# A change to a kernel

A Trainium2 kernel in raw Bass. Each change is traced through the code before it is run; then its result is given, and at the end why.

## The inputs

From the reference program:

~~~python
D_MODEL = 1024
BATCH = 1
SEQ = 1024
DEPTH = 1
DEC_BATCH = 8
DEC_SEQ = 1
PAST_LEN = 8192
PAGE_SIZE = 128
D_POOL = D_MODEL // 2
D_MLSTM = D_MODEL - D_POOL
POOL_WINDOWS = (2, 4, 8, 16)
POOL_GROUPS = len(POOL_WINDOWS)
POOL_GC = D_POOL // POOL_GROUPS
POOL_BUF = max(POOL_WINDOWS) - 1
NH = 4
DH = D_MLSTM // NH
MLSTM_CHUNK = 64
D_FF = 4 * D_MODEL
IN_DIM = D_POOL + 4 * D_MLSTM + 2 * NH
ALPHA = (2.0 * DEPTH) ** 0.25
BETA = (8.0 * DEPTH) ** -0.25
LN_EPS = 1e-5
kernel_name = "hymba_pool_mlstm_deepnorm_step"
_drawn_inputs = setup_inputs
def setup_inputs(seed: int = 0) -> dict:
    key = jax.random.key(seed)
    ks = jax.random.split(key, 24)
    nrm = jax.random.normal
    f32 = jnp.float32
    x_prompt = nrm(ks[0], (BATCH, SEQ, D_MODEL), f32)
    x_sample = nrm(ks[1], (DEC_BATCH, DEC_SEQ, D_MODEL), f32)
    state_pool = nrm(ks[2], (DEPTH, DEC_BATCH, POOL_BUF, D_POOL), f32)
    state_C = 0.5 * nrm(ks[3], (DEPTH, DEC_BATCH, NH, DH, DH), f32)
    state_n = 0.5 * nrm(ks[4], (DEPTH, DEC_BATCH, NH, DH), f32)
    state_m = nrm(ks[5], (DEPTH, DEC_BATCH, NH), f32)
    w_in = nrm(ks[6], (DEPTH, D_MODEL, IN_DIM), f32) * D_MODEL ** -0.5
    i_bias = 0.1 * nrm(ks[7], (DEPTH, NH), f32)
    f_bias = jnp.broadcast_to(jnp.linspace(3.0, 6.0, NH, dtype=f32), (DEPTH, NH)) + 0.1 * nrm(ks[8], (DEPTH, NH), f32)
    b_gate = jnp.concatenate([i_bias, f_bias], axis=-1)
    w_pool = nrm(ks[9], (DEPTH, POOL_GROUPS, POOL_GC, POOL_GC), f32) * POOL_GC ** -0.5
    pool_scale = 1.0 + 0.02 * nrm(ks[10], (DEPTH, D_POOL), f32)
    w_out = nrm(ks[11], (DEPTH, D_MODEL, D_MODEL), f32) * (D_MODEL ** -0.5) * BETA
    ln1_g = 1.0 + 0.02 * nrm(ks[12], (DEPTH, D_MODEL), f32)
    ln1_b = 0.02 * nrm(ks[13], (DEPTH, D_MODEL), f32)
    w_ff1 = nrm(ks[14], (DEPTH, D_MODEL, D_FF), f32) * D_MODEL ** -0.5
    b_ff1 = 0.02 * nrm(ks[15], (DEPTH, D_FF), f32)
    w_ff2 = nrm(ks[16], (DEPTH, D_FF, D_MODEL), f32) * (D_FF ** -0.5) * BETA
    b_ff2 = 0.02 * nrm(ks[17], (DEPTH, D_MODEL), f32)
    ln2_g = 1.0 + 0.02 * nrm(ks[18], (DEPTH, D_MODEL), f32)
    ln2_b = 0.02 * nrm(ks[19], (DEPTH, D_MODEL), f32)
    return {"x_prompt": x_prompt, "x_sample": x_sample,
            "state_pool": state_pool, "state_C": state_C, "state_n": state_n, "state_m": state_m,
            "w_in": w_in, "b_gate": b_gate, "w_pool": w_pool, "pool_scale": pool_scale,
            "w_out": w_out, "ln1_g": ln1_g, "ln1_b": ln1_b, "w_ff1": w_ff1, "b_ff1": b_ff1,
            "w_ff2": w_ff2, "b_ff2": b_ff2, "ln2_g": ln2_g, "ln2_b": ln2_b}
def setup_inputs(seed=0):
    import zlib
    import numpy as np
    out = dict(_drawn_inputs(seed))
    spreads = {}
    factors = {'pool_scale': 21.752,
     'ln1_g': 2.777,
     'b_ff1': 4.704,
     'b_ff2': 18.593,
     'ln2_g': 8.333,
     'ln2_b': 8.223,
     'ln1_b': 6.832}
    for name, (base, spread) in spreads.items():
        noise = np.random.default_rng([zlib.crc32(name.encode()), seed]).standard_normal(out[name].shape)
        drawn = base * np.exp(spread * noise) if base else spread * noise
        out[name] = jnp.asarray(drawn.astype(out[name].dtype))
    for name, factor in factors.items():
        out[name] = (out[name] * factor).astype(out[name].dtype)
    return out
~~~

## The kernel

This version passes the check below. Parts that the changes do not touch are left out, as marked.

~~~python
from contextlib import ExitStack
import concourse.bass as bass
from concourse import mybir
F32, F32R = mybir.dt.float32, mybir.dt.float32r
ACT = mybir.ActivationFunctionType
ALU = mybir.AluOpType
AX = mybir.AxisListType
P = 128
SEQ, NS = 1024, 8
D = 1024
KC = D // P
NT = SEQ + NS
NBLK = 3
BLK = NT // NBLK
NH, DH = 4, 128
WINDOWS = (2, 4, 8, 16)
NBUF = max(WINDOWS) - 1
NCH = SEQ // P
DFF = 4 * D
FG = 512
NG = DFF // FG
UW = 256
ALPHA = 2.0 ** 0.25
EPS = 1e-5
TILES = [(BLK * b + P * j, min(P, BLK - P * j)) for b in range(NBLK) for j in range(3)]
PROJ = [("A", 0), ("B", 0), ("A", 1), ("B", 1), ("A", 2), ("B", 2), ("A", 3), ("B", 3), ("U", 1), ("U", 0)]
U_OUT = 1 + len(PROJ)
U_FFN = U_OUT + NBLK * (D // UW)
N_GATE = NBLK
N_PROJ = N_GATE + 6 * len(PROJ)
N_OUT = N_PROJ + NBLK * KC
GATE_ROWS = 36
PAIRS = NCH // 2
def build_layer(nc, a):
    ctx = ExitStack()
    with ctx:
# ... lines 37 to 44 left out
        XROW = NT * 4
# ... lines 46 to 51 left out
        XH = at("x_hi", [P, KC, NT], o_xh, F32R)
        XL = at("x_lo", [P, KC, NT], o_xl, F32R)
        Y = at("y_acc", [P, KC, NT], o_r1)
        RAW = at("w_raw", [P, 2, KC * UW], o_raw)
        WH = at("w_hi", [P, 2, KC * UW], o_wh, F32R)
        WL = at("w_lo", [P, 2, KC * UW], o_wl, F32R)
# ... lines 58 to 60 left out
        HH = at("h_hi", [P, FG // P, NT], o_r2, F32R)
        HL = at("h_lo", [P, FG // P, NT], o_r2 + 4 * XROW, F32R)
        XNAT = at("x_nat_all", [P, len(TILES), D], o_r1)
# ... lines 64 to 67 left out
        RC = row("gate_rows", 0)
# ... lines 69 to 76 left out
        ONES = put("ones", [P, P])
        CST = put("const_T", [P, 92])
        BC = put("bc_cols", [P, 4, NH, NS])
        COLS = put("gate_cols", [P, NCH, 4, NH])
        SM = put("sample_qkv", [P, 3, NH, NS])
        ST = put("sample_tmp", [P, 10, NH, NS])
        US = put("u_last", [P, 4, NBUF + NS])
        NO = put("n_out", [P, 36])
        WSUM = put("win_state", [P, 4, NS])
        SMALL = put("small", [P, 64])
        INV = put("inv_count", [P, 16])
        TAIL = SMALL[:, 49:64]
        LNT = put("ln_stats", [P, 2, 20])
        o_lay = cur[0]
        E = put("decay", [P, 2, P])
        PT = put("probs", [P, 2, P])
        KW = put("k_weighted", [P, 2, P])
        QI = put("q_inter", [P, 2, P])
        HN = put("h_nat", [P, 2, P])
        VA = put("v_aug", [P, 2, DH + 1])
        CA = put("state_ring", [P, 3, DH + 1])
# ... lines 98 to 100 left out
        RBL = put("rows_lo", [P, NT], F32R)
        SEL = put("select", [P, 2, NH, P], F32R)
# ... lines 103 to 107 left out
        RT = at("relu", [P, 2, BLK], o_lay + 4096)
        SQ = at("relu_sq", [P, 2, BLK], o_lay + 4096 + 2 * BLK * 4)
        assert R["relu_sq"] <= o_xn
        XN = at("x_nat", [P, 2, D], o_xn)
        RS = at("res_nat", [P, 2, D], o_xn + 8192)
        GB = at("ln2_gb", [P, 2, D], o_xn)
        OUT = [at("out0", [P, D], o_xn + 8192), at("out1", [P, D], o_xn + 12288), at("out2", [P, D], o_lay)]
        UN = at("u_nat", [P, 4 * P], o_xn)
        NN = at("n_nat", [P, P], o_xn + 2048)
        bank = [ctx.enter_context(nc.psum_tensor(f"bank{i}", [P, 512], F32)) for i in range(8)]
        B_, S_, T_, D_, N_ = bank[3:8]
        def sem(name):
            return ctx.enter_context(nc.semaphore(name))
        raw_in = [sem("raw_in0"), sem("raw_in1")]
        hi_done, lo_done = sem("hi_done"), sem("lo_done")
        gemm_done, gemm_read = sem("gemm_done"), sem("gemm_read")
        x_in = [sem(f"x_in{b}") for b in range(NBLK)]
        small_in, bias_in, consts = sem("small_in"), sem("bias_in"), sem("consts")
        xT_ready, x_hi, x_lo = sem("xT_ready"), sem("x_hi_done"), sem("x_lo_done")
        stT_ready, stT_read = sem("stT_ready"), sem("stT_read")
        act_row, dve_row = sem("act_row"), sem("dve_row")
        colT, colT_read = sem("colT"), sem("colT_read")
# ... lines 130 to 134 left out
        C_ready, den_ready, r_ready, y_ready = sem("C_ready"), sem("den_ready"), sem("r_ready"), sem("y_ready")
        ncol_ready, state_out = sem("ncol_ready"), sem("state_out")
        c_in, prod_ready, smp_num = sem("c_in"), sem("prod_ready"), sem("smp_num")
        smp, smp_y, smp_n = sem("smp_step"), sem("smp_y"), sem("smp_n")
        kvs_T, kvs_read, vm_ready, outer_ready = sem("kvs_T"), sem("kvs_read"), sem("vm_ready"), sem("outer_ready")
        C_new, c_out = sem("C_new"), sem("c_out")
        win_step, pooled, mixed, mixed_read = sem("win_step"), sem("pooled"), sem("mixed"), sem("mixed_read")
        nat_T, nat_read, nat_out, outs = sem("nat_T"), sem("nat_read"), sem("nat_out"), sem("outs")
        cat_hi, cat_lo = sem("cat_hi"), sem("cat_lo")
        xn_in = [sem("xn_in0"), sem("xn_in1")]
        mixT_ready, res_done, ln_dve, ln_sqrt, ln_norm = (
            sem("mixT_ready"), sem("res_done"), sem("ln_dve"), sem("ln_sqrt"), sem("ln_norm"))
        nT_ready, xv_ready, x1_hi, x1_lo, x1_acc = (
# ... lines 148 to 154 stand in the diff
        block = ctx.enter_context(nc.Block())
        def wslot(t, s):
            return t[:, s % 2, :].rearrange("p (k n) -> p k n", k=KC)
        def wslot2(t, s):
            return t[:, s % 2, :].rearrange("p (k n) -> p k n", k=FG // P)
        def gslot(t):
            return t[:, 0, 0:KC * GATE_ROWS].rearrange("p (k n) -> p k n", k=KC)
        def blk(b):
            return slice(BLK * b, BLK * (b + 1))
# ... lines 164 to 167 left out
        G1, B1, B2, PS, BF = 0, 8, 16, 24, 28
        n0T = CST[:, 60:92].rearrange("p (b h) -> p h b", h=NH)
        pr, sa = slice(0, SEQ), slice(SEQ, NT)
        raw_count = [0, 0]
        RAW_AT = []
        for u in range(U_FFN):
            raw_count[u % 2] += 32 if 1 <= u <= 8 else 16
# ... lines 175 to 180 stand in the diff
            t0, n = TILES[t]
            np_ = min(n, SEQ - t0)
            parts = [(tile[0:np_, :], dram_p[0, t0:t0 + np_, :])]
            if np_ < n:
                parts.append((tile[np_:n, :], dram_s[:, 0, :]))
# ... lines 186 to 190 left out
        def arrived(t, n_slots):
            return 16 * (t // n_slots + 1 + (t == len(TILES) - 1))
        def pair(p):
            h, j = p // PAIRS, p % PAIRS
            return h, j, slice(2 * P * j, 2 * P * (j + 1))
        def gap_pair(u, i):
            gap = 6 * (u - 3) + i
            return (gap % 3, gap // 3) if gap >= 0 else (None, None)
# ... lines 199 to 204 stand in the diff
                token_dma(sp, XNAT[0:TILES[t][1], t, :], a["x_prompt"], a["x_sample"], t, True, x_in[0])
            with nc.allow_non_contiguous_dma(reason="eight gate columns"):
                sp.dma_start(wslot(RAW, 0)[:, :, 0:2 * NH], w_in_v[:, :, 2560:2568]).then_inc(raw_in[0], 16)
            for t in range(3, len(TILES)):
                token_dma(sp, XNAT[0:TILES[t][1], t, :], a["x_prompt"], a["x_sample"], t, True, x_in[t // 3])
            for u in range(1, U_OUT):
                kind, j = PROJ[u - 1]
                if u >= 2:
                    sp.wait_ge(lo_done, u - 1)
                slot = wslot(RAW, u)
                if kind == "U":
                    sp.dma_start(slot, w_in_v[:, :, UW * j:UW * (j + 1)]).then_inc(raw_in[u % 2], 16)
# ... lines 217 to 250 left out
        def _(pool):
# ... lines 252 to 311 left out
            for t in range(len(TILES)):
                for x in ((0, 1) if t == 0 else (t + 1,)):
                    if x < len(TILES):
                        if x >= 2:
                            pool.wait_ge(res_done, x - 1)
                        token_dma(pool, XN[0:TILES[x][1], x % 2, :], a["x_prompt"], a["x_sample"], x, True, xn_in[x % 2])
# ... lines 318 to 320 left out
                if t % 3 == 2:
                    x1_hi_part(pool, t)
            pool.wait_ge(res_done, len(TILES))
            for i, name in enumerate(("ln2_g", "ln2_b")):
# ... lines 325 to 331 stand in the diff
            pool.wait_ge(state_out, 16 * NH)
        @block.scalar
        def _(act):
            A = nc.scalar.activation
            r = 0
            for name, n in (("ln1_g", 8), ("ln1_b", 8), ("b_ff2", 8), ("pool_scale", 4), ("b_ff1", 32)):
# ... lines 338 to 342 left out
            with nc.allow_non_contiguous_dma(reason="a few words"):
                act.dma_start(SMALL[0:NH, 0:1], a["b_gate"][0:1, 0:NH].rearrange("a h -> h a")).then_inc(bias_in, 16)
                act.dma_start(SMALL[0:NH, 1:2], a["b_gate"][0:1, NH:2 * NH].rearrange("a h -> h a")).then_inc(bias_in, 16)
                act.dma_start(SMALL[0:NH, 8:16], a["state_m"][0].rearrange("b h -> h b")).then_inc(bias_in, 16)
            def split_hi(u):
                act.wait_ge(raw_in[u % 2], RAW_AT[u])
                if u >= 2:
                    act.wait_ge(gemm_done, outputs_to(u - 2))
                if u == 0:
                    act.wait_ge(dve_row, ROW_PAD)
                    A(gslot(WH)[:, :, 0:NH], wslot(RAW, 0)[:, :, 0:NH], ACT.Copy)
                    A(gslot(WH)[:, :, 32:32 + NH], wslot(RAW, 0)[:, :, NH:2 * NH], ACT.Copy).then_inc(hi_done, 1)
                else:
                    A(WH[:, u % 2, :], RAW[:, u % 2, :], ACT.Copy).then_inc(hi_done, 1)
# ... lines 357 to 407 left out
            def decay_and_v(p):
# ... lines 409 to 412 left out
                for i in range(2):
                    A(E[:, i, :], B_[:, P * i:P * (i + 1)], ACT.Exp,
                      bias=COLS[:, 2 * j + i, 0, h:h + 1]).then_inc(E_ready, 1)
# ... lines 416 to 426 left out
            for u in range(1, U_OUT):
                split_hi(u + 1)
# ... lines 429 to 431 left out
                for i in range(6):
                    evac(u, i)
                    part, p = gap_pair(u, i)
                    if part == 0:
# ... lines 436 to 456 stand in the diff
                act.wait_ge(ln_dve, 4 * t + 2)
                A(LNT[0:n, q, 15:16], LNT[0:n, q, 14:15], ACT.Sqrt).then_inc(ln_sqrt, 1)
            def x1_T(t):
                n = TILES[t][1]
                act.wait_ge(nT_ready, t + 1)
                if t:
                    act.wait_ge(x1_acc, t)
                else:
                    act.wait_ge(vm_ready, 8)
                    act.wait_ge(outer_ready, 8)
                for f in range(KC):
                    A(XV[:, f, 0:n], (T_, D_)[f // 4][:, P * (f % 4):P * (f % 4) + n], ACT.Identity,
# ... lines 469 to 476 stand in the diff
                    A(UN[0:NBUF + NS, :], B_[0:NBUF + NS, :], ACT.Copy).then_inc(nat_read, 1)
                    act.wait_ge(kvs_T, 1)
# ... lines 479 to 526 stand in the diff
                A(LNT[0:n, q, 15:16], LNT[0:n, q, 14:15], ACT.Sqrt).then_inc(l2_sqrt, 1)
                act.wait_ge(l2_dve, 4 * t + 4)
                if t >= 3:
                    act.wait_ge(out_done[t % 3], 16 * (t // 3))
                for half in range(2):
                    A(OUT[t % 3][0:n, 512 * half:512 * (half + 1)], bank[(6, 0)[q] + half][0:n, :], ACT.Identity,
                      bias=LNT[0:n, q, 17:18], scale=LNT[0:n, q, 16:17]).then_inc(l2_norm, 1)
        @block.vector
        def _(dve):
            V = nc.vector
            stt = V.scalar_tensor_tensor
            def split_lo(u):
                dve.wait_ge(hi_done, u + 1)
                if u == 0:
                    raw, hi, lo = wslot(RAW, 0), gslot(WH).bitcast(F32), gslot(WL)
                    V.tensor_tensor(lo[:, :, 0:NH], raw[:, :, 0:NH], hi[:, :, 0:NH], ALU.subtract)
                    V.tensor_tensor(lo[:, :, 32:32 + NH], raw[:, :, NH:2 * NH], hi[:, :, 32:32 + NH],
                                    ALU.subtract).then_inc(lo_done, 1)
                else:
                    V.tensor_tensor(WL[:, u % 2, :], RAW[:, u % 2, :], WH[:, u % 2, :].bitcast(F32),
                                    ALU.subtract).then_inc(lo_done, 1)
# ... lines 548 to 699 left out
            for u in range(1, U_OUT):
# ... lines 701 to 705 left out
                if u == 9:
                    dve.wait_ge(smp_kept, 3 * NH)
                    V.tensor_tensor(ST[:, 0, :, :], q_s, k_s, ALU.mult)
                    step(V.tensor_tensor(ST[:, 2, :, :], q_s, iw_s, ALU.mult))
                    V.tensor_tensor(ST[:, 1, :, :], n0T, ST[:, 2, :, :], ALU.mult).then_inc(prod_ready, 1)
                    V.memset(TA[:, 0:8], 0.0)
                    win(V.memset(TB[:, 0:8], 0.0))
                for i in range(6):
                    part, p = gap_pair(u, i)
                    if part is not None:
                        (att1, att2, att3)[part](p)
# ... lines 717 to 728 stand in the diff
            V.tensor_tensor(Y[:, 4:8, sa], Y[:, 4:8, sa], num, ALU.mult).then_inc(smp_y, 1)
            V.tensor_tensor(ST[:, 0, :, :], k_s, dw_s, ALU.mult)
            V.tensor_tensor(ST[:, 8, :, :], v_s, dw_s, ALU.mult).then_inc(smp_n, 1)
# ... lines 732 to 741 stand in the diff
                    dve.wait_ge(outer_ready, i - 1)
                V.tensor_tensor(VM[0:32, i % 2, :, :], KVN[0:32, 1:2, :].to_broadcast([32, 4, P]),
                                IDN[0:32, 4 * i:4 * i + 4].rearrange("p (a o) -> p a o", o=1).to_broadcast([32, 4, P]),
                                ALU.mult).then_inc(vm_ready, 1)
            def new_C(i):
                dve.wait_ge(outer_ready, i + 1)
                for x in range(4):
                    h, s = (4 * i + x) // NS, (4 * i + x) % NS
                    stt(C0[:, h, s, :], C0[:, h, s, :], BC[:, 1, h, s:s + 1], (B_, N_)[i % 2][:, P * x:P * (x + 1)],
                        ALU.mult, ALU.add).then_inc(C_new, 1)
# ... lines 752 to 763 left out
            def ln1_a(t):
                n, q = TILES[t][1], t % 2
                dve.wait_ge(xn_in[q], arrived(t, 2))
                dve.wait_ge(mixT_ready, t + 1)
                if t >= 2:
                    dve.wait_ge(nT_ready, t - 1)
                for half in range(2):
                    cs = slice(512 * half, 512 * (half + 1))
                    last = stt(RS[0:n, q, cs], XN[0:n, q, cs], ALPHA, (B_, S_)[half][0:n, :], ALU.mult, ALU.add)
                last.then_inc(res_done, 1)
                dve.wait_ge(res_done, t + 1)
                layer_norm_numbers(RS[0:n, q, 0:512], RS[0:n, q, 512:1024], t, ln_dve, ln_aggr, ln_sqrt)
            def ln1_b(t):
                t0, n = TILES[t]
                dve.wait_ge(x1_hi, t + 1)
                V.tensor_tensor(XL[:, :, t0:t0 + n], XV[:, :, 0:n], XH[:, :, t0:t0 + n].bitcast(F32),
                                ALU.subtract).then_inc(x1_lo, 1)
                stt(Y[:, :, t0:t0 + n], XV[:, :, 0:n], ALPHA, CST[:, B2:B2 + 8].rearrange("p (k o) -> p k o", o=1)
# ... lines 782 to 792 stand in the diff
                    if j < 3:
# ... lines 794 to 849 stand in the diff
                return nc.tensor.matmul(out, lhsT, rhs, start=start, stop=stop, skip_group_check=True)
# ... lines 851 to 888 stand in the diff
                    pe.wait_ge(P_ready, p)
                    if p >= 2:
                        pe.wait_ge(y_ready, p - 1)
                    for i in range(2):
                        last = tr(S_[:, 256 + P * i:256 + P * (i + 1)], HN[:, i, :])
                    if p == NPAIR:
                        last.then_inc(s_ready, 1)
# ... lines 896 to 898 left out
                h, j, cs = pair(p)
                kT, qT, vT = QKV[h % 2][:, 1, :], QKV[h % 2][:, 0, :], QKV[h % 2][:, 2, :]
                for g in range(2):
                    mm(B_[:, 256 * g:256 * (g + 1)], SEL[:, g, h, :], RBH[:, cs], True, False)
                    last = mm(B_[:, 256 * g:256 * (g + 1)], SEL[:, g, h, :], RBL[:, cs], False, True)
                last.then_inc(bc_ready, 1)
                for i in range(2):
                    c = slice(P * (2 * j + i), P * (2 * j + i + 1))
                    last = mm(S_[:, P * i:P * (i + 1)], kT[:, c], qT[:, c])
# ... lines 908 to 913 left out
            def att2(p):
# ... lines 915 to 917 left out
                for i in range(2):
                    last = mm(D_[:, 129 * i:129 * (i + 1)], KW[:, i, :], VA[:, i, :])
                last.then_inc(dC_ready, 1)
            def att3(p):
# ... lines 922 to 927 left out
                for i in range(2):
                    c = 2 * j + i
                    out = N_[:, 129 * i:129 * (i + 1)]
                    last = mm(out, PT[:, i, :], VA[:, i, :], True, c == 0)
                    if c:
                        last = mm(out, QI[:, i, :], CA[:, c % 3, :], False, True)
                if p >= NPAIR - NH:
                    s = p - (NPAIR - NH)
                    if s == 0:
                        pe.wait_ge(c_in, 16 * NH)
                        pe.wait_ge(prod_ready, 1)
                        mm(N_[:, 300:364], ONES[:, :], ST[:, 0:2, :, :].rearrange("p a h b -> p (a h b)"))
                    for b in range(NS):
                        last = mm(N_[:, 264 + b:265 + b], C0[:, s, b, :], ST[:, 2, s, b:b + 1])
# ... lines 942 to 955 stand in the diff
                for i in range(6):
# ... lines 957 to 962 stand in the diff
            att1(NPAIR)
            for i, g in enumerate((3, 2, 1, 0)):
                pe.wait_ge(pooled, i + 1)
                for b in range(NBLK):
                    if i == 0:
                        pe.wait_ge(gemm_read, N_PROJ - 2 + b)
                    else:
                        pe.wait_ge(mixed_read, 3 * (i - 1) + b + 1)
                    mm(bank[b][:, 0:BLK], WP[:, g, :], Y[:, g, blk(b)]).then_inc(mixed, 1)
            def outer(i):
                pe.wait_ge(vm_ready, i + 1)
                if i >= 2:
                    pe.wait_ge(C_new, 4 * (i - 1))
                mm((B_, N_)[i % 2][:, :], KVN[0:32, 0, :],
                   VM[0:32, i % 2, :, :].rearrange("p a n -> p (a n)")).then_inc(outer_ready, 1)
            def mix_T(t):
                t0, n = TILES[t]
                pe.wait_ge(gemm_read, N_PROJ + KC * (t // 3 + 1))
                if t:
                    pe.wait_ge(res_done, t)
                else:
                    pe.wait_ge(C_new, 32)
                for f in range(KC):
                    last = tr((B_, S_)[f // 4][0:n, P * (f % 4):P * (f % 4 + 1)], Y[:, f, t0:t0 + n])
                last.then_inc(mixT_ready, 1)
            def norm_T(t):
                t0, n = TILES[t]
                pe.wait_ge(ln_norm, t + 1)
                if t:
                    pe.wait_ge(xv_ready, KC * t)
                for f in range(KC):
                    last = tr((T_, D_)[f // 4][:, P * (f % 4):P * (f % 4) + n], RS[0:n, t % 2, P * f:P * (f + 1)])
                last.then_inc(nT_ready, 1)
# ... lines 996 to 1006 stand in the diff
                                last = tr(B_[0:NBUF + NS, P * g:P * (g + 1)], US[:, g, :])
                            last.then_inc(nat_T, 1)
                            pe.wait_ge(smp_n, 2)
                            pe.wait_ge(ncol_ready, NH)
# ... lines 1011 to 1065 stand in the diff
def kernel(**inputs):
    import numpy as _np
    import concourse.bacc as _bacc
    from concourse import mybir as _mybir
# ... lines 1070 to 1081 left out
~~~

## The check

Each version is built for the chip and then run in the instruction-level simulator with its race detector on. The run must end, and the outputs must be finite and agree with the reference within bounds. A version can fail by a data race, a semaphore race, a deadlock, NaN or inf, wrong values, a read of memory that it has not written, or a refusal by the build. The simulator fills memory that was never written with NaN and refuses most reads of bytes that still belong to an earlier tile. The race detector takes semaphore waits and drains, with what follows from them, as order. Queue order serves between TensorE's matmuls and transposes, except in the row-tile case below; on another engine it does not order a compute instruction's write after an earlier compute instruction's read, whatever the distance. It also counts as data races, when nothing orders them, two engines on one PSUM bank and 32-partition quadrant, reads included; two matmuls from different row tiles of one tiling mode into one bank and quadrant; and two Pool instructions in which different Q7 cores both read or both write the same 16 partitions, the cores being counted from each operand's start partition. A wait on an engine's compute instruction covers its earlier compute instructions. Most reads of SBUF or PSUM bytes last written under another tensor's name are refused, padding included.

## Change 1, to the kernel above

~~~diff
--- before.py
+++ after.py
@@ -148,7 +148,7 @@
             sem("nT_ready"), sem("xv_ready"), sem("x1_hi"), sem("x1_lo"), sem("x1_acc"))
         bf_ready, sq_done, h_hi, h_lo = sem("bf_ready"), sem("sq_done"), sem("h_hi"), sem("h_lo")
         down_done, down_read = sem("down_done"), sem("down_read")
-        ln_aggr, l2_aggr = sem("ln_aggr"), sem("l2_aggr")
+        ln_aggr, l2_aggr, l2_pool = sem("ln_aggr"), sem("l2_aggr"), sem("l2_pool")
         gb_in, l2_T, l2_dve, l2_sqrt, l2_norm, l2_g, l2_b = (
             sem("gb_in"), sem("l2_T"), sem("l2_dve"), sem("l2_sqrt"), sem("l2_norm"), sem("l2_g"), sem("l2_b"))
         out_done = [sem(f"out_done{i}") for i in range(3)]
@@ -175,6 +175,7 @@
             RAW_AT.append(raw_count[u % 2])
         def outputs_to(u):
             return N_GATE + 6 * u if u < U_OUT else N_PROJ + 2 * (u - U_OUT + 1)
+        RAW_AT.append(raw_count[U_FFN % 2] + 16)
         def ffn_raw(i):
             return raw_count[(U_FFN + i) % 2] + 16 * (i // 2 + 1)
         def token_dma(eng, tile, dram_p, dram_s, t, to_sbuf, s):
@@ -199,6 +200,8 @@
         UCH = {(9, 0): 3, (9, 1): 2, (10, 0): 1, (10, 1): 0}
         ROW_PAD, ROW_INV, ROW_M, ROW_NEGM, ROW_Z, ROW_A, ROW_W, ROW_LO, ROW_RX = 1, 2, 6, 7, 8, 9, 10, 11, 12
         NPAIR = NH * PAIRS
+        LN1_LAST = {1: ((0, 7),), 2: ((1, 6),), 3: ((0, 8),), 4: ((1, 7),), 6: ((1, 8),)}
+        LN2_EARLY = {9: 0, 11: 1, 13: 2, 17: 3, 19: 4, 21: 5}
         @block.sync
         def _(sp):
             for t in range(3):
@@ -325,7 +328,12 @@
                 pool.dma_start(GB[:, i, :], a[name][0:1, :].to_broadcast([P, D])).then_inc(gb_in, 16)
             pool.wait_ge(gb_in, 32)
             for t, (t0, n) in enumerate(TILES):
-                pool.wait_ge(l2_g, t + 1)
+                if t < 6:
+                    pool.wait_ge(l2_norm, 2 * t + 2)
+                    G.tensor_tensor(OUT[t % 3][0:n, :], OUT[t % 3][0:n, :], GB[0:n, 0, :], ALU.mult).then_inc(l2_pool, 1)
+                    pool.wait_ge(l2_pool, t + 1)
+                else:
+                    pool.wait_ge(l2_g, t - 5)
                 G.tensor_tensor(OUT[t % 3][0:n, :], OUT[t % 3][0:n, :], GB[0:n, 1, :], ALU.add).then_inc(l2_b, 1)
             pool.wait_ge(outs, 16 * 3)
             pool.wait_ge(c_out, 16 * NH)
@@ -436,21 +444,31 @@
                         decay_and_v(p)
                     elif part == 2:
                         divide(p)
+            def cat_hi_part(b, heads):
+                ks = slice(4, 8) if heads else slice(0, 4)
+                if heads and b == 0:
+                    act.wait_ge(y_ready, NPAIR)
+                if heads and b == NBLK - 1:
+                    act.wait_ge(smp_y, 1)
+                if not heads:
+                    act.wait_ge(mixed_read, 10 + b)
+                A(XH[:, ks, blk(b)], Y[:, ks, blk(b)], ACT.Copy).then_inc(cat_hi, 1)
             for i, g in enumerate((3, 2, 1, 0)):
+                if i == 2:
+                    cat_hi_part(0, True)
                 for b in range(NBLK):
                     act.wait_ge(mixed, 3 * i + b + 1)
                     A(Y[:, g, blk(b)], bank[b][:, 0:BLK], ACT.Copy, scale=CST[:, PS + g:PS + g + 1]).then_inc(mixed_read, 1)
-            act.wait_ge(mixed_read, 12)
-            act.wait_ge(y_ready, NPAIR)
-            act.wait_ge(smp_y, 1)
-            for b in range(NBLK):
-                A(XH[:, :, blk(b)], Y[:, :, blk(b)], ACT.Copy).then_inc(cat_hi, 1)
+            cat_hi_part(0, False)
+            for b in (1, 2):
+                cat_hi_part(b, True)
+                cat_hi_part(b, False)
             def mix_evac(u, f):
                 b, j = (u - U_OUT) // 4, (u - U_OUT) % 4
                 n = N_PROJ + 2 * (u - U_OUT) + f
                 act.wait_ge(gemm_done, n + 1)
                 if f == 0 and j == 0:
-                    act.wait_ge(cat_lo, b + 1)
+                    act.wait_ge(cat_lo, 2 * b + 2)
                 A(Y[:, 2 * j + f, blk(b)], bank[n % 3][:, 0:BLK], ACT.Copy).then_inc(gemm_read, 1)
             def ln1_sqrt(t):
                 n, q = TILES[t][1], t % 2
@@ -469,8 +487,7 @@
                       scale=CST[:, G1 + f:G1 + f + 1], bias=CST[:, B1 + f:B1 + f + 1]).then_inc(xv_ready, 1)
             for u in range(U_OUT, U_FFN):
                 b, j = (u - U_OUT) // 4, (u - U_OUT) % 4
-                if u + 1 < U_FFN:
-                    split_hi(u + 1)
+                split_hi(u + 1)
                 mix_evac(u, 0)
                 if u == U_OUT:
                     act.wait_ge(nat_T, 1)
@@ -479,48 +496,50 @@
                     A(KVN[0:32, :, :], T_[0:32, 0:256].rearrange("p (i n) -> p i n", i=2), ACT.Copy).then_inc(kvs_read, 1)
                     act.wait_ge(nat_T, 2)
                     A(NN[0:36, :], D_[0:36, 0:P], ACT.Copy).then_inc(nat_read, 1)
-                if b:
-                    t = 3 * (b - 1) + j
-                    if j < 3:
-                        ln1_sqrt(t)
-                    if j >= 1:
-                        x1_T(t - 1)
+                if b and j < 3:
+                    ln1_sqrt(3 * (b - 1) + j)
                 mix_evac(u, 1)
-            for t in range(6, 9):
-                ln1_sqrt(t)
-                if t > 6:
-                    x1_T(t - 1)
-            x1_T(8)
+                if b and j >= 1:
+                    x1_T(3 * (b - 1) + j - 1)
+            def ffn_hi(g, i):
+                s = U_FFN + i
+                act.wait_ge(raw_in[s % 2], g * 32 + ffn_raw(i))
+                if i < 2:
+                    act.wait_ge(down_done, g * 24 + (20, 24)[i])
+                else:
+                    act.wait_ge(gemm_done, g * 12 + (N_OUT + (10, 12)[i - 2]))
+                A(WH[:, s % 2, :], RAW[:, s % 2, :], ACT.Copy).then_inc(hi_done, 1)
+            def hidden(g, i):
+                n, c = N_OUT + i, i % 4
+                act.wait_ge(gemm_done, g * 12 + (n + 1))
+                act.wait_ge(h_hi, g * 12 + (i + 1))
+                A(RT[:, i % 2, :], bank[n % 3][:, 0:BLK], ACT.Relu,
+                  bias=SMALL[:, 4 + c:5 + c]).then_inc(gemm_read, 1)
+                act.wait_ge(gemm_read, g * 12 + (n + 1))
+                act.wait_ge(h_lo, g * 12 + (i + 1))
+                A(SQ[:, i % 2, :], RT[:, i % 2, :], ACT.Square).then_inc(sq_done, 1)
+            def mlp_step(g, between=None, last=False):
+                A(SMALL[:, 4:8], CST[:, bass.ds(g * 4 + BF, 4)], ACT.Copy).then_inc(bf_ready, 1)
+                ffn_hi(g, 1)
+                act.wait_ge(bf_ready, g + 1)
+                for i in range(12):
+                    if i == 10:
+                        ffn_hi(g, 2)
+                    hidden(g, i)
+                    if between:
+                        between(i)
+                ffn_hi(g, 3)
+                if not last:
+                    ffn_hi(g + 1, 0)
+            def last_ln1(i):
+                for kind, t in LN1_LAST.get(i, ()):
+                    (ln1_sqrt, x1_T)[kind](t)
             act.wait_ge(state_out, 16 * NH)
-            with act.Fori(0, NG) as g:
-                def ffn_hi(i):
-                    s = U_FFN + i
-                    act.wait_ge(raw_in[s % 2], g * 32 + ffn_raw(i))
-                    if i < 2:
-                        act.wait_ge(down_done, g * 24 + 12 * (i + 1))
-                    else:
-                        act.wait_ge(gemm_done, g * 12 + (N_OUT + 6 * (i - 1)))
-                    A(WH[:, s % 2, :], RAW[:, s % 2, :], ACT.Copy).then_inc(hi_done, 1)
-                def hidden(i):
-                    n = N_OUT + i
-                    c = 2 * (i // 6) + i % 2
-                    act.wait_ge(gemm_done, g * 12 + (n + 1))
-                    act.wait_ge(h_hi, g * 12 + (i + 1))
-                    A(RT[:, i % 2, :], bank[n % 3][:, 0:BLK], ACT.Relu,
-                      bias=SMALL[:, 4 + c:5 + c]).then_inc(gemm_read, 1)
-                    act.wait_ge(gemm_read, g * 12 + (n + 1))
-                    act.wait_ge(h_lo, g * 12 + (i + 1))
-                    A(SQ[:, i % 2, :], RT[:, i % 2, :], ACT.Square).then_inc(sq_done, 1)
-                A(SMALL[:, 4:8], CST[:, bass.ds(g * 4 + BF, 4)], ACT.Copy).then_inc(bf_ready, 1)
-                ffn_hi(0)
-                ffn_hi(1)
-                act.wait_ge(bf_ready, g + 1)
-                for i in range(6):
-                    hidden(i)
-                ffn_hi(2)
-                for i in range(6, 12):
-                    hidden(i)
-                ffn_hi(3)
+            ln1_sqrt(6)
+            mlp_step(0, last_ln1)
+            with act.Fori(1, NG - 1) as g:
+                mlp_step(g)
+            mlp_step(NG - 1, last=True)
             for t, (t0, n) in enumerate(TILES):
                 q = t % 2
                 act.wait_ge(l2_dve, 4 * t + 2)
@@ -717,12 +736,18 @@
                     if u >= 9 and i in (3, 5):
                         window(UCH[u, i // 4], N_GATE + 6 * (u - 1) + (3 if i == 3 else 6))
             gate_h(NPAIR - 1)
+            def cat_lo_part(b, heads):
+                ks = slice(4, 8) if heads else slice(0, 4)
+                dve.wait_ge(cat_hi, 2 * b + (1 if heads else 2))
+                V.tensor_tensor(XL[:, ks, blk(b)], Y[:, ks, blk(b)], XH[:, ks, blk(b)].bitcast(F32),
+                                ALU.subtract).then_inc(cat_lo, 1)
             s_, nq, num = ST[:, 5, :, :], ST[:, 6, :, :], ST[:, 7, :, :]
             step(V.tensor_tensor(s_, s_, dw_s, ALU.mult))
             V.tensor_tensor(ST[:, 3, :, :], s_, v_s, ALU.mult)
             step(V.tensor_tensor(nq, nq, s_, ALU.add))
             V.tensor_tensor(num, num, ST[:, 3, :, :], ALU.add)
             step(V.tensor_tensor(ST[:, 4, :, :], nq, em_s, ALU.max))
+            cat_lo_part(0, True)
             step(stt(nq, nq, -1.0, ST[:, 4, :, :], ALU.mult, ALU.max))
             step(V.reciprocal(ST[:, 4, :, :], nq))
             step(V.tensor_tensor(num, num, ST[:, 4, :, :], ALU.mult))
@@ -732,10 +757,10 @@
             NO_s = NO[:, 0:32].rearrange("p (h b) -> p h b", h=NH)
             step(V.tensor_tensor(NO_s, n0T, iw_s, ALU.mult))
             V.tensor_tensor(NO_s, NO_s, ST[:, 0, :, :], ALU.add).then_inc(smp_n, 1)
-            for b in range(NBLK):
-                dve.wait_ge(cat_hi, b + 1)
-                V.tensor_tensor(XL[:, :, blk(b)], Y[:, :, blk(b)], XH[:, :, blk(b)].bitcast(F32),
-                                ALU.subtract).then_inc(cat_lo, 1)
+            cat_lo_part(0, False)
+            for b in (1, 2):
+                cat_lo_part(b, True)
+                cat_lo_part(b, False)
             def vmask(i):
                 dve.wait_ge(kvs_read, 1)
                 if i >= 2:
@@ -782,11 +807,13 @@
                     .to_broadcast([P, KC, n]), ALU.mult, ALU.add).then_inc(x1_acc, 1)
             for u in range(U_OUT, U_FFN):
                 b, j = (u - U_OUT) // 4, (u - U_OUT) % 4
-                if u + 1 < U_FFN:
-                    split_lo(u + 1)
+                if u == U_OUT:
+                    vmask(0)
+                split_lo(u + 1)
                 if b == 0:
                     for i in (2 * j, 2 * j + 1):
-                        vmask(i)
+                        if i < 7:
+                            vmask(i + 1)
                         new_C(i)
                 else:
                     t = 3 * (b - 1) + j
@@ -794,56 +821,68 @@
                         ln1_a(t)
                     if j >= 1:
                         ln1_b(t - 1)
-            for t in range(6, 9):
-                ln1_a(t)
-                if t > 6:
-                    ln1_b(t - 1)
-            ln1_b(8)
-            dve.wait_ge(x1_acc, 9)
             dve.sem_inc(h_hi, 2)
             dve.sem_inc(h_lo, 2)
             dve.sem_inc(down_read, 3)
-            with dve.Fori(0, NG) as g:
-                def ffn_lo(i):
-                    s = U_FFN + i
-                    dve.wait_ge(hi_done, g * 4 + (s + 1))
-                    V.tensor_tensor(WL[:, s % 2, :], RAW[:, s % 2, :], WH[:, s % 2, :].bitcast(F32),
-                                    ALU.subtract).then_inc(lo_done, 1)
-                def hidden(i):
-                    c, b = 2 * (i // 6) + i % 2, i % 6 // 2
-                    dve.wait_ge(sq_done, g * 12 + (i + 1))
-                    V.tensor_tensor(HH[:, c, blk(b)], RT[:, i % 2, :], RT[:, i % 2, :], ALU.mult).then_inc(h_hi, 1)
-                    dve.wait_ge(h_hi, g * 12 + (i + 3))
-                    V.tensor_tensor(HL[:, c, blk(b)], SQ[:, i % 2, :], HH[:, c, blk(b)].bitcast(F32),
-                                    ALU.subtract).then_inc(h_lo, 1)
-                def add_down(i):
-                    o, b = 4 * (i // 12) + i % 4, i % 12 // 4
-                    dve.wait_ge(down_done, g * 24 + (24 + i + 1))
-                    V.tensor_tensor(Y[:, o, blk(b)], Y[:, o, blk(b)], bank[3 + i % 3][:, 0:BLK], ALU.add).then_inc(down_read, 1)
-                ffn_lo(0)
-                ffn_lo(1)
-                for i in range(6):
-                    hidden(i)
-                ffn_lo(2)
-                for i in range(6, 12):
-                    hidden(i)
-                ffn_lo(3)
-                for i in range(24):
-                    add_down(i)
-            def scale2(t):
-                n = TILES[t][1]
-                dve.wait_ge(l2_norm, 2 * t + 2)
-                V.tensor_tensor(OUT[t % 3][0:n, :], OUT[t % 3][0:n, :], GB[0:n, 0, :], ALU.mult).then_inc(l2_g, 1)
-            dve.wait_ge(gb_in, 32)
-            for t in range(len(TILES)):
+            dve.wait_ge(c_out, 16 * NH)
+            def ffn_lo(g, i):
+                s = U_FFN + i
+                dve.wait_ge(hi_done, g * 4 + (s + 1))
+                V.tensor_tensor(WL[:, s % 2, :], RAW[:, s % 2, :], WH[:, s % 2, :].bitcast(F32),
+                                ALU.subtract).then_inc(lo_done, 1)
+            def hidden(g, i):
+                c, b = i % 4, i // 4
+                dve.wait_ge(sq_done, g * 12 + (i + 1))
+                V.tensor_tensor(HH[:, c, blk(b)], RT[:, i % 2, :], RT[:, i % 2, :], ALU.mult).then_inc(h_hi, 1)
+                dve.wait_ge(h_hi, g * 12 + (i + 3))
+                V.tensor_tensor(HL[:, c, blk(b)], SQ[:, i % 2, :], HH[:, c, blk(b)].bitcast(F32),
+                                ALU.subtract).then_inc(h_lo, 1)
+            def add_down(g, m):
+                o, b = m % 8, m // 8
+                dve.wait_ge(down_done, g * 24 + (24 + m + 1))
+                V.tensor_tensor(Y[:, o, blk(b)], Y[:, o, blk(b)], bank[3 + m % 3][:, 0:BLK], ALU.add).then_inc(down_read, 1)
+            def mlp_step(g, between=None, after=None):
+                ffn_lo(g, 1)
+                for i in range(12):
+                    if i == 10:
+                        ffn_lo(g, 2)
+                    hidden(g, i)
+                    if between:
+                        between(i)
+                ffn_lo(g, 3)
+                for m in range(24):
+                    if m == 20 and after is None:
+                        ffn_lo(g + 1, 0)
+                    add_down(g, m)
+                    if after:
+                        after(m)
+            def last_ln1(i):
+                for kind, t in LN1_LAST.get(i, ()):
+                    (ln1_a, ln1_b)[kind](t)
+            def ln2_numbers(t):
                 n, q = TILES[t][1], t % 2
                 dve.wait_ge(l2_T, t + 1)
                 if t >= 2:
                     dve.wait_ge(l2_norm, 2 * (t - 1))
                 layer_norm_numbers(bank[(6, 0)[q]][0:n, :], bank[(6, 0)[q] + 1][0:n, :], t, l2_dve, l2_aggr, l2_sqrt)
-                if t:
-                    scale2(t - 1)
-            scale2(len(TILES) - 1)
+            def ln2_gain(t):
+                n = TILES[t][1]
+                dve.wait_ge(l2_norm, 2 * t + 2)
+                V.tensor_tensor(OUT[t % 3][0:n, :], OUT[t % 3][0:n, :], GB[0:n, 0, :], ALU.mult).then_inc(l2_g, 1)
+            def early_ln2(m):
+                if m in LN2_EARLY:
+                    ln2_numbers(LN2_EARLY[m])
+            ln1_a(6)
+            mlp_step(0, last_ln1)
+            with dve.Fori(1, NG - 1) as g:
+                mlp_step(g)
+            mlp_step(NG - 1, after=early_ln2)
+            dve.wait_ge(gb_in, 32)
+            for t in (6, 7, 8):
+                ln2_numbers(t)
+                if t > 6:
+                    ln2_gain(t - 1)
+            ln2_gain(8)
         @block.tensor
         def _(pe):
             def mm(out, lhsT, rhs, start=True, stop=True):
@@ -851,38 +890,48 @@
             def tr(out, in_):
                 n = in_.shape[0]
                 return nc.tensor.transpose(out, in_, IDN[0:n, 0:n])
-            def split_product(out, w_hi, w_lo, x_hi_, x_lo_, nk):
-                for k in range(nk):
-                    mm(out, w_hi(k), x_hi_(k), k == 0, False)
+            def split_product(out, w_hi, w_lo, x_hi_, x_lo_, ks, before=None):
+                for i, k in enumerate(ks):
+                    if before:
+                        before(k)
+                    mm(out, w_hi(k), x_hi_(k), i == 0, False)
                     mm(out, w_hi(k), x_lo_(k), False, False)
-                    last = mm(out, w_lo(k), x_hi_(k), False, k == nk - 1)
+                    last = mm(out, w_lo(k), x_hi_(k), False, i == len(ks) - 1)
                 return last
+            def x_block(b):
+                pe.wait_ge(x_in[b], 16 * (3 + (b == NBLK - 1)))
+                for s in range(6 * b, 6 * b + 6):
+                    t, half = s // 2, s % 2
+                    n = TILES[t][1]
+                    if s >= 4:
+                        pe.wait_ge(x_lo, s - 3)
+                    for k in range(4):
+                        last = tr(bank[3 + s % 4][:, P * k:P * k + n],
+                                  XNAT[0:n, t, P * (4 * half + k):P * (4 * half + k + 1)])
+                    last.then_inc(xT_ready, 1)
+            def gates(b):
+                pe.wait_ge(x_lo, 6 * b + 6)
+                split_product(bank[b][0:GATE_ROWS, 0:BLK], lambda k: gslot(WH)[:, k, :], lambda k: gslot(WL)[:, k, :],
+                              lambda k: XH[:, k, blk(b)], lambda k: XL[:, k, blk(b)], range(KC)).then_inc(gemm_done, 1)
             pe.wait_ge(consts, 1)
-            for s in range(2 * len(TILES)):
-                t, half = s // 2, s % 2
-                n = TILES[t][1]
-                if s % 6 == 0:
-                    pe.wait_ge(x_in[s // 6], 16 * (3 + (s == 12)))
-                if s >= 4:
-                    pe.wait_ge(x_lo, s - 3)
-                for k in range(4):
-                    last = tr(bank[3 + s % 4][:, P * k:P * k + n], XNAT[0:n, t, P * (4 * half + k):P * (4 * half + k + 1)])
-                last.then_inc(xT_ready, 1)
+            x_block(0)
+            x_block(1)
+            pe.wait_ge(lo_done, 1)
+            gates(0)
+            x_block(2)
+            gates(1)
+            gates(2)
             pe.wait_ge(small_in, 16 * 8)
             pe.wait_ge(x_lo, 2 * len(TILES))
             tr(B_[:, 0:92], CN[0:92, :]).then_inc(stT_ready, 1)
             for g in range(4):
                 last = tr(S_[:, P * g:P * g + NS * NBUF], SPN[0:NS * NBUF, P * g:P * (g + 1)])
             last.then_inc(stT_ready, 1)
-            pe.wait_ge(lo_done, 1)
-            for b in range(NBLK):
-                split_product(bank[b][0:GATE_ROWS, 0:BLK], lambda k: gslot(WH)[:, k, :], lambda k: gslot(WL)[:, k, :],
-                              lambda k: XH[:, k, blk(b)], lambda k: XL[:, k, blk(b)], KC).then_inc(gemm_done, 1)
-            def unit_product(u, f, b, n):
+            def unit_product(u, f, b, n, ks=range(KC), before=None):
                 pe.wait_ge(gemm_read, n - 2)
                 cs = slice(P * f, P * (f + 1))
                 return split_product(bank[n % 3][:, 0:BLK], lambda k: wslot(WH, u)[:, k, cs], lambda k: wslot(WL, u)[:, k, cs],
-                                     lambda k: XH[:, k, blk(b)], lambda k: XL[:, k, blk(b)], KC)
+                                     lambda k: XH[:, k, blk(b)], lambda k: XL[:, k, blk(b)], ks, before)
             def att1(p):
                 if p:
                     pe.wait_ge(hn_ready, 2 * p)
@@ -942,14 +991,6 @@
                 last.then_inc(num_ready, 1)
             for u in range(1, U_OUT):
                 pe.wait_ge(lo_done, u + 1)
-                if u == 2:
-                    pe.wait_ge(dve_row, ROW_RX)
-                    pe.wait_ge(stT_read, 2)
-                    for i in range(2):
-                        for c in range(4):
-                            last = tr((T_, D_)[i][:, P * c:P * (c + 1)], RC[:, P * (4 * i + c):P * (4 * i + c + 1)])
-                        last.then_inc(colT, 1)
-                    mm(N_[:, 0:P], ONES[:, :], ST[:, 0:4, :, :].rearrange("p a h b -> p (a h b)")).then_inc(colT, 1)
                 if u == 3:
                     pe.wait_ge(colT_read, 3)
                     pe.wait_ge(consts, 4)
@@ -957,6 +998,14 @@
                     n = N_GATE + 6 * (u - 1) + i
                     f = UCH[u, i // 3] % 2 if u >= 9 else i // 3
                     unit_product(u, f, i % 3, n).then_inc(gemm_done, 1)
+                    if u == 2 and i == 1:
+                        pe.wait_ge(dve_row, ROW_RX)
+                        pe.wait_ge(stT_read, 2)
+                        for x in range(2):
+                            for c in range(4):
+                                last = tr((T_, D_)[x][:, P * c:P * (c + 1)], RC[:, P * (4 * x + c):P * (4 * x + c + 1)])
+                            last.then_inc(colT, 1)
+                        mm(N_[:, 0:P], ONES[:, :], ST[:, 0:4, :, :].rearrange("p a h b -> p (a h b)")).then_inc(colT, 1)
                     part, p = gap_pair(u, i)
                     if part is not None:
                         (att1, att2, att3)[part](p)
@@ -996,11 +1045,15 @@
             for u in range(U_OUT, U_FFN):
                 b, j = (u - U_OUT) // 4, (u - U_OUT) % 4
                 pe.wait_ge(lo_done, u + 1)
-                if j == 0:
-                    pe.wait_ge(cat_lo, b + 1)
+                def operands(k, b=b):
+                    if k in (0, 4):
+                        pe.wait_ge(cat_lo, 2 * b + (1 if k else 2))
                 for f in range(2):
                     n = N_PROJ + 2 * (u - U_OUT) + f
-                    unit_product(u, f, b, n).then_inc(gemm_done, 1)
+                    if n < N_PROJ + 3:
+                        pe.wait_ge(mixed_read, 10 + n - N_PROJ)
+                    unit_product(u, f, b, n, (4, 5, 6, 7, 0, 1, 2, 3),
+                                 operands if j == f == 0 else None).then_inc(gemm_done, 1)
                     if b == 0:
                         if u == U_OUT and f == 0:
                             for g in range(4):
@@ -1011,55 +1064,66 @@
                             tr(T_[0:32, 0:P], SM[:, 1, :, :].rearrange("p h b -> p (h b)"))
                             tr(T_[0:32, P:2 * P], ST[:, 8, :, :].rearrange("p h b -> p (h b)")).then_inc(kvs_T, 1)
                             tr(D_[0:36, 0:P], NO[:, :]).then_inc(nat_T, 1)
+                        else:
                             pe.wait_ge(nat_read, 1)
-                        outer(2 * j + f)
-                    elif f == 0:
+                            outer(2 * j + f - 1)
+                    else:
                         t = 3 * (b - 1) + j
-                        if j >= 1:
+                        if b == 1 and j == f == 0:
+                            outer(7)
+                        if f == 0 and j < 3:
+                            mix_T(t)
+                        elif f == 1 and j >= 1:
                             norm_T(t - 1)
-                        if j < 3:
-                            mix_T(t)
             mix_T(6)
-            norm_T(6)
-            mix_T(7)
-            norm_T(7)
-            mix_T(8)
-            norm_T(8)
-            pe.wait_ge(x1_lo, 9)
             pe.sem_inc(down_done, 24)
-            with pe.Fori(0, NG) as g:
-                for i in range(2):
-                    s = U_FFN + i
-                    pe.wait_ge(lo_done, g * 4 + (s + 1))
-                    for b in range(NBLK):
-                        for f in range(2):
-                            n = N_OUT + 6 * i + 2 * b + f
-                            pe.wait_ge(gemm_read, g * 12 + (n - 2))
-                            cs = slice(P * f, P * (f + 1))
-                            split_product(bank[n % 3][:, 0:BLK], lambda k: wslot(WH, s)[:, k, cs],
-                                                 lambda k: wslot(WL, s)[:, k, cs], lambda k: XH[:, k, blk(b)],
-                                                 lambda k: XL[:, k, blk(b)], KC).then_inc(gemm_done, 1)
-                for i in range(2):
-                    s = U_FFN + 2 + i
-                    pe.wait_ge(lo_done, g * 4 + (s + 1))
-                    for b in range(NBLK):
-                        if i == 0:
-                            pe.wait_ge(h_lo, g * 12 + (2 + 6 + 2 * b + 2))
-                        for o in range(4):
-                            m = 12 * i + 4 * b + o
-                            pe.wait_ge(down_read, g * 24 + (m + 1))
-                            cs = slice(P * o, P * (o + 1))
-                            split_product(bank[3 + m % 3][:, 0:BLK], lambda k: wslot2(WH, s)[:, k, cs],
-                                                 lambda k: wslot2(WL, s)[:, k, cs], lambda k: HH[:, k, blk(b)],
-                                                 lambda k: HL[:, k, blk(b)], FG // P).then_inc(down_done, 1)
-            pe.wait_ge(down_read, 3 + 24 * NG)
-            for t, (t0, n) in enumerate(TILES):
+            def mlp_step(g, between=None, after=None):
+                for i in range(12):
+                    b, s, f = i // 4, U_FFN + i % 4 // 2, i % 2
+                    n, cs = N_OUT + i, slice(P * f, P * (f + 1))
+                    if i in (0, 2):
+                        pe.wait_ge(lo_done, g * 4 + (s + 1))
+                    if between and f == 0 and i % 4 == 0:
+                        pe.wait_ge(x1_lo, 3 * (b + 1))
+                    pe.wait_ge(gemm_read, g * 12 + (n - 2))
+                    split_product(bank[n % 3][:, 0:BLK], lambda k: wslot(WH, s)[:, k, cs], lambda k: wslot(WL, s)[:, k, cs],
+                                  lambda k: XH[:, k, blk(b)], lambda k: XL[:, k, blk(b)], range(KC)).then_inc(gemm_done, 1)
+                    if between:
+                        between(i)
+                for m in range(24):
+                    b, s, o = m // 8, U_FFN + 2 + m % 8 // 4, m % 4
+                    cs = slice(P * o, P * (o + 1))
+                    if m in (0, 4):
+                        pe.wait_ge(lo_done, g * 4 + (s + 1))
+                    if m % 8 == 0:
+                        pe.wait_ge(h_lo, g * 12 + (2 + 4 * (b + 1)))
+                    pe.wait_ge(down_read, g * 24 + (m + 1))
+                    split_product(bank[3 + m % 3][:, 0:BLK], lambda k: wslot2(WH, s)[:, k, cs],
+                                  lambda k: wslot2(WL, s)[:, k, cs], lambda k: HH[:, k, blk(b)],
+                                  lambda k: HL[:, k, blk(b)], range(FG // P)).then_inc(down_done, 1)
+                    if after:
+                        after(m)
+            def last_ln1(i):
+                for kind, t in LN1_LAST.get(i, ()):
+                    (mix_T, norm_T)[kind](t)
+            def sum_T(t):
+                t0, n = TILES[t]
                 q = t % 2
+                pe.wait_ge(down_read, 3 + 24 * (NG - 1) + KC * (t // 3 + 1))
                 if t >= 2:
                     pe.wait_ge(l2_norm, 2 * (t - 1))
                 for f in range(KC):
                     last = tr(bank[(6, 0)[q] + f // 4][0:n, P * (f % 4):P * (f % 4 + 1)], Y[:, f, t0:t0 + n])
                 last.then_inc(l2_T, 1)
+            def early_ln2(m):
+                if m in LN2_EARLY:
+                    sum_T(LN2_EARLY[m])
+            mlp_step(0, last_ln1)
+            with pe.Fori(1, NG - 1) as g:
+                mlp_step(g)
+            mlp_step(NG - 1, after=early_ln2)
+            for t in (6, 7, 8):
+                sum_T(t)
 _OUTS = [("y_prompt", (1, 1024, 1024)), ("y_sample", (8, 1, 1024)), ("pool_p", (1, 1, 15, 512)),
          ("C_p", (1, 1, 4, 128, 128)), ("n_p", (1, 1, 4, 128)), ("m_p", (1, 1, 4)), ("pool_s", (1, 8, 15, 512)),
          ("C_s", (1, 8, 4, 128, 128)), ("n_s", (1, 8, 4, 128)), ("m_s", (1, 8, 4))]
~~~

### Trace

1. Hunks in order.
- Semaphore `l2_pool` is added.
- `RAW_AT` gains an entry for unit 23 (U_OUT = 11, U_FFN = 23).
- Tables `LN1_LAST` and `LN2_EARLY` are added.
- Pool applies the gain itself on OUT for t < 6.
- ACT: the concatenation is split into head and pool parts, `cat_hi` counts to 6, x1_T moves after `mix_evac(u, 1)`, and FFN steps 0 and 7 are peeled with a new unit order.
- DVE: the matching `cat_lo`, `vmask` one ahead, FFN, LN1 of tiles 7 and 8 inside step 0, LN2 of tiles 0..5 inside step 7. The wait on `x1_acc` 9 goes and a `c_out` wait comes.
- PE: gates interleaved with x transposes, colT moved, operand order 4..7,0..3, outer shifted by one, FFN reordered, sum_T early.

2. Gates. `gates(b)` waits `x_lo` 6b+6, which is half-tiles 0..6b+5, exactly its block. It writes banks 0..2, while x_block uses 3..6. stT transposes still wait `x_lo` 18. New is that `lo_done` 1 is awaited before `x_block(2)`. Could DVE place split_lo(0) behind x_lo 13..18? That would be a deadlock. DVE's and ACT's order there stands in left-out lines. SP loads the gate columns right after three tiles, so nothing printed forces that cycle, but this stays open.

3. colT after u=2, i=1. Could ACT be waiting for colT before evac(2,0)? PE's product there is n=10 and waits `gemm_read` 8, supplied by unit 1's evacuations. So PE reaches colT without any unit-2 evacuation. `colT_read` 3 is still awaited at u=3.

4. Concatenation. ACT emits (0,heads)=1, (0,pool)=2, (1,heads)=3, up to 6. DVE waits 2b+1 and 2b+2, and PE `operands` waits `cat_lo` 2b+1 at k=4 and 2b+2 at k=0. The pool part waits `mixed_read` 10+b, which is i=3 of block b. Sample columns are in block 2, guarded by `smp_y`. DVE's cat_lo_part(0,True) precedes smp_y, but ACT's cat_hi 1 needs only `y_ready` 16 and mixes 0..5, so there is no cycle. XH overwrites follow all projections, since ACT has waited `mixed` 6, behind them on PE. Banks 0..2 are reused at n=63..65 after `mixed_read` 10..12. `mix_evac` overwrites Y after `cat_lo` 2b+2.

5. Outer products. PE issues outer(0) at u=11 f=1, outer(6) at u=14 f=1, and outer(7) at u=15 f=0. DVE at u=11 runs vmask(0), split_lo(12), vmask(1), new_C(0), vmask(2) (outer_ready 1), new_C(1) (outer_ready 2). outer(1) is at u=12 f=0 and needs `lo_done` 13, given by split_lo(12) just before. At the end, new_C(7) needs outer(7), behind unit 15, which needs split_lo(15), issued at u=14's start. mix_T(0) then waits `C_new` 32. outer(0) overwrites B_ after `nat_read` 1. vmask(0) needs `kvs_read`, which depends on PE's f=0 of unit 11 only, and split_lo(11) was earlier.

6. LN1 in the loop. mix_T(t) now precedes norm_T(t-1). mix_T(1) needs `res_done` 1, from ln1_a(0). norm_T(0) needs `ln_norm` 1. ACT runs ln1_sqrt(1), evacuates f=1, then x1_T(0), and PE's f=1 product waits only for older evacuations. D_ and T_ sample reads on ACT precede the evacuations that mix_T waits for.

7. FFN weights. split_hi(23) waits raw_count[1]+16, equal to ffn_raw(0), and outputs_to(21)=N_PROJ+22, the last use of slot 1. ffn_hi(g,2) waits N_OUT+10+12g: slot-1 units are i=0,1,4,5,8,9, so 10 is right. ffn_hi(g,3) waits 12. ffn_hi(g+1,0) waits (g+1)*24+20: with 24 preset, that is m=19, the last user of slot 1. ffn_hi(g+1,1) waits all 24. `hi_done` for split 23 is 24 and DVE's ffn_lo(g,1) waits 25+4g. DVE's ffn_lo(g+1,0) at m=20 needs PE m=19, which needs adds 0..16, done.

8. FFN data. hidden i writes HH c=i%4, block i//4, and PE waits `h_lo` 12g+2+4(b+1), matching with preset 2. HH is rewritten in the next step after add_down(23). `SMALL[:, 4:8]` is rewritten after ACT itself waited on each hidden's `gemm_read`, and read after `bf_ready`. The first HH writes follow the `c_out` wait; its issuer is left out. Steps 0, 1..6 and 7 make eight if `Fori`'s second argument is the end.

9. Step 0 with LN1. Order on all three engines: after i=1 tile 7 a, i=2 tile 6 b, i=3 tile 8 a, i=4 tile 7 b, i=6 tile 8 b.
- ln1_a(8) waits `nT_ready` 7, norm_T(6) at i=2. norm_T(7) waits `xv_ready` 56, x1_T(6).
- PE's block reads wait `x1_lo` 3, 6, 9 at i=0, 4, 8, each after its transposes were issued.
- If Pool rounds tile 6 only after norm 7, ln1_a(7) is already ahead of ln1_b(6) on DVE.
- Banks 3..6 are handed to down products behind `lo_done` of ffn_lo(0,2), issued at i=10 after ln1_b(8).

10. The removed `x1_acc` 9 wait. DVE's DRAIN does not make its own read-after-write safe, as the Trainium skill says in "VectorE: DVE Perf Modes". add_down(0,0) reads Y written by ln1_b. It waits `down_done` 25. PE's m=0 waited ffn_lo(0,2)'s `lo_done`, which follows ln1_b(8) on DVE. The order holds by that chain.

11. XV, RT and SQ. RT starts at o_lay+4096. XV's declaration is left out. x1_T(0)'s waits on vm_ready and outer_ready suggest it shares VM's place, and its [P, 8, 128] tile needs 4096 bytes, but this is not proved.

12. Early LN2. sum_T(0) at m=9 writes banks 6,7, unused by down banks 3..5. It waits `down_read` 171+8, block 0 complete. sum_T(1) at m=11 writes banks 0,1. Has ACT finished hidden(9) and (10)? The `gemm_read` wait at i=11 covers only up to hidden(8). But m=4 waited ffn_lo(g,3), which follows DVE hidden(11), which waited `sq_done`. That orders it. sum_T(3) at m=17 waits 171+16 and `l2_norm` 4, which frees banks 0,1. Tiles 6..8 wait 171+24.

13. Stalls in step 7. DVE's ln2_numbers(5) waits `l2_norm` 8. ACT's t=3 waits `out_done[0]` 16, fed by Pool, which for t<6 needs only `l2_norm`, `gb_in` and `l2_pool`. None depends on later DVE work. SP's output waits are left out. For t=6..8 Pool waits `l2_g` 1..3, matching three ln2_gain calls. OUT[0..1] lie over RS and OUT[2] at o_lay, all last used in step 0. GB lies over XN, reloaded after `res_done` 9.

14. Pool's new multiply has SBUF operands from partition 0, so each core keeps its own partitions, and the add waits `l2_pool` t+1. It is legal.

15. Weighing. No printed line shows a fault. The riskiest new access is sum_T(1) into banks 0 and 1, closed by `pe.wait_ge(lo_done, g * 4 + (s + 1))` at m=4. The remaining danger is the early `lo_done` 1 wait against unseen DVE/ACT order, then XV's unseen place and the unseen `c_out` issuer. The forecast is a pass.

Verdict before the run: it passes the check (chance of passing: 77 in 100).

### Result

The version passed the check.

## Why change 1 passed

A near version failed with a data race:

~~~text
PsumBankConflict: PSUM bank conflict (core 0): PE WRITE(bank0) and the earlier Activation READ(bank0) both use PSUM bank 0, partitions 0-31, and nothing orders them: the earlier instruction is Activation instruction #209 and engine PE is only synchronized with Activation instructions through #208.
Prior Instruction I-873 : ACT Activation wait:S[mixed]>=10 out=[dt.float32@y_acc_51_set:[[8256, 128], [1, 344]]] in=[dt.float32@bank0_set:[[512, 128], [1, 344]], 0, dt.float32@const_T_74_set+24:[[92, 128], [1, 1]], 0] func=ActivationFunctionType.Copy  update:S[mixed_read]++1
[cut]
~~~

From that version to this one:

~~~diff
--- before.py
+++ after.py
@@ -1051,4 +1051,6 @@
                 for f in range(2):
                     n = N_PROJ + 2 * (u - U_OUT) + f
+                    if n < N_PROJ + 3:
+                        pe.wait_ge(mixed_read, 10 + n - N_PROJ)
                     unit_product(u, f, b, n, (4, 5, 6, 7, 0, 1, 2, 3),
                                  operands if j == f == 0 else None).then_inc(gemm_done, 1)
~~~

The tightest place is bank reuse at the start of the output product. The pooled mix evacuates `bank[b]` on ACT: evacuations 10, 11 and 12 read banks 0, 1 and 2. Outputs n = 63, 64 and 65 then write those banks.

The new operand order starts with chunk 4, guarded only by `cat_lo` 1. That follows `cat_hi` 1, which ACT issues after six evacuations. PE's own mix loop last waited for `mixed_read` 9, and `gemm_read` n-2 does not count mix evacuations. So nothing orders n = 63 behind evacuation 10.

The added lines do: `if n < N_PROJ + 3:` and `pe.wait_ge(mixed_read, 10 + n - N_PROJ)` give 10, 11 and 12, one for each bank.

The near version lacks only these lines. Its message names PE's write of bank0 against ACT's read with `wait:S[mixed]>=10`, and says PE is synchronized only through #208; #209 is that tenth evacuation. Before the change, ACT waited for `mixed_read` 12 ahead of every `cat_hi`, and `cat_lo` 1 carried that to PE.

The rule is in the message and in the PSUM page of the skill: two engines on one bank and quadrant must be ordered. On a chip the page gives `PSUM_COLLISION` and wrong data; not run there.

The trace in hindsight. The forecast was right. Step 4 decided it: it recounts to n=63..65 after `mixed_read` 10..12, the very waits the near version lacks. It did not say that `cat_lo` 1 alone leaves the tenth evacuation unordered, and step 15 ranked sum_T(1) as riskiest instead.

One detail is false: step 9 hands banks 3..6 to the down products, but `bank[3 + m % 3]` uses only banks 3..5, as step 12 says; its ordering argument stands for those banks. The other steps hold as far as the printed code shows. Step 2 rested on left-out DVE and ACT order, step 8 on an unseen `c_out` issuer, step 11 on the unseen place of XV, step 13 partly on unseen output waits. Step 13's "all last used in step 0" likewise leans on left-out declarations. The pass settles, for the simulator, that the early `lo_done` wait does not deadlock and that these overlaps raise no race.

To carry over. When a PE product is allowed to start on part of its operands, check whether the old full-operand wait also released its output PSUM bank, and count, per bank, the wait that now orders the earlier reader.
